# A change to a kernel

A Trainium2 kernel in Tile for eight cores. Each change is traced through the code before it is run; then its result is given, and at the end why.

## The inputs

From the reference program:

~~~python
D_MODEL = 1024
BATCH = 1
SEQ = 1024
DEPTH = 2
DEC_BATCH = 1
DEC_SEQ = 512
PAST_LEN = 128
N_META = 16
HEAD_DIM = 64
BLOCK = 128
WINDOW = 128
ROPE_THETA = 10000.0
EPS = 1e-6
NEG_INF = -1e30
A_WIDTH = D_MODEL // 2
A_HEADS = A_WIDTH // HEAD_DIM
A_KV_HEADS = A_HEADS // 4
A_GROUP = A_HEADS // A_KV_HEADS
B_WIDTH = D_MODEL - A_WIDTH
B_VDIM = 2 * HEAD_DIM
B_HEADS = B_WIDTH // B_VDIM
MIX_WIDTH = A_WIDTH + B_WIDTH
A_Q = A_HEADS * HEAD_DIM
A_KV = A_KV_HEADS * HEAD_DIM
B_QK = 2 * B_HEADS * HEAD_DIM
IN_SIZES = (A_Q, A_KV, A_KV, A_WIDTH, B_QK, B_QK, B_WIDTH, B_WIDTH)
IN_WIDTH = A_Q + 2 * A_KV + A_WIDTH + 2 * B_QK + 2 * B_WIDTH
kernel_name = 'hymba_style_window_gqa_diff_attn_encoder'
_drawn_inputs = setup_float32
def setup_float32(seed: int = 0) -> dict:
    key = jax.random.key(0)
    ks = jax.random.split(key, 14)
    f32 = jnp.float32
    return {
        'x_prompt': jax.random.normal(ks[0], (BATCH, SEQ, D_MODEL), f32),
        'x_sample': jax.random.normal(ks[1], (DEC_BATCH, DEC_SEQ, D_MODEL), f32),
        'meta_tokens': jax.random.normal(ks[2], (N_META, D_MODEL), f32),
        'w_in': jax.random.normal(ks[3], (DEPTH, D_MODEL, IN_WIDTH), f32) * D_MODEL ** -0.5,
        'w_out': jax.random.normal(ks[4], (DEPTH, MIX_WIDTH, D_MODEL), f32) * MIX_WIDTH ** -0.5,
        'pre_norm_g': 1.0 + 0.02 * jax.random.normal(ks[5], (DEPTH, D_MODEL), f32),
        'post_norm_g': 1.0 + 0.02 * jax.random.normal(ks[6], (DEPTH, D_MODEL), f32),
        'sink_logits': 0.5 * jax.random.normal(ks[7], (DEPTH, A_HEADS), f32),
        'lambda_q1': 0.1 * jax.random.normal(ks[8], (DEPTH, HEAD_DIM), f32),
        'lambda_k1': 0.1 * jax.random.normal(ks[9], (DEPTH, HEAD_DIM), f32),
        'lambda_q2': 0.1 * jax.random.normal(ks[10], (DEPTH, HEAD_DIM), f32),
        'lambda_k2': 0.1 * jax.random.normal(ks[11], (DEPTH, HEAD_DIM), f32),
        'subln_g': 1.0 + 0.02 * jax.random.normal(ks[12], (DEPTH, B_VDIM), f32),
    }
def setup_float32(seed=0):
    import zlib
    import numpy as np
    out = dict(_drawn_inputs(seed))
    spreads = {}
    factors = {}
    for name, (base, spread) in spreads.items():
        noise = np.random.default_rng([zlib.crc32(name.encode()), seed]).standard_normal(out[name].shape)
        drawn = base * np.exp(spread * noise) if base else spread * noise
        out[name] = __import__('jax').numpy.asarray(drawn.astype(out[name].dtype))
    for name, factor in factors.items():
        out[name] = (out[name] * factor).astype(out[name].dtype)
    return out
def setup_inputs():
    return {k: jnp.asarray(v).astype(jnp.bfloat16) for k, v in setup_float32(0).items()}
~~~

## The kernel

This version passes the check below. Parts that the changes do not touch are left out, as marked.

~~~python
import math
from contextlib import ExitStack
import numpy as np
import ml_dtypes
import concourse.bass as bass
from concourse import mybir
from concourse.libnrt import PhysicalAddress, get_dma_mask_from_physical, logical_to_physical_core_id
F32 = mybir.dt.float32
BF = mybir.dt.bfloat16
ALU = mybir.AluOpType
ACTF = mybir.ActivationFunctionType
AX = mybir.AxisListType
# ... lines 13 to 15 left out
T = 196
# ... lines 17 to 62 left out
def emit(tc, ins, outs, tabs, safe, flag):
    tab_d, cst_d, mm_d = tabs
    nc = tc.nc
    V, A, P, G = nc.vector, nc.scalar, nc.tensor, nc.gpsimd
# ... lines 67 to 74 left out
    with tc.sbuf_pool(name="const", bufs=1) as cp, \
# ... lines 76 to 79 left out
        def big(name):
            return pp.tile([128, 2, 512], F32, name=name, tag="big", bufs=2)
        def acc(name, dt=F32):
            return pp.tile([128, 512 if dt == F32 else 1024], dt, name=name, tag="acc", bufs=3)
        def misc(name, dt=F32):
            return pp.tile([128, 512 if dt == F32 else 1024], dt, name=name, tag="misc", bufs=1)
        A.preload_act_table_set(LOADSETS)
        with tc.manual_schedule():
            ends = {}
            def open_gather():
                ends["P"] = wp.tile([128, 8, 1024], BF, name="ea", tag="w_aq")
                ends["S"] = wp.tile([64, 8, 1024], BF, name="eb", tag="w_ag") if safe else wp.tile([128, 4, 1024], BF, name="eb", tag="w_bk")
# ... lines 92 to 169 left out
            W = {}
            def load_w(l, nm):
                off, n = w_specs[nm]
                if nm in ("aq", "ag"):
                    W[nm[1], l] = wp.tile([128, 8, 1024], BF, name=f"w_{nm}{l}", tag=f"w_{nm}")
# ... lines 175 to 196 left out
            if safe:
# ... lines 198 to 202 left out
                V.tensor_scalar(sink8[:], sinkf[:], 8.0, None, ALU.mult)
# ... lines 204 to 211 left out
            def vectors(r0, r1):
                pv = misc(f"pvec{r0}", BF)
# ... lines 214 to 235 left out
            PAs = {s: ap.tile([128, FS[s] // 16 if s == "P" else 4, 3, 128], BF, name=f"PA{s}") for s in "PS"}
            V.tensor_copy(VBs[:, 4:6, 128], vm[:])
            V.tensor_copy(VAs[:, 4:6, 64], vm[:])
            xT, hT, sq = {}, {}, {}
# ... lines 240 to 242 left out
            for s, x, n in (("S", xb, 68), ("P", xa, 128)):
                F = FS[s]
                newT(xT, "xT", s, 0), newT(hT, "hT", s, 0), newT(sq, "sq", s, 0, 1)
                pt = acc(f"ptx{s}", BF)
                ptv = pt[:, 0:8 * F].rearrange("p (c t) -> p c t", t=F)
                for c in range(8):
                    P.transpose(ptv[:, c, :], x[0:n, 128 * c:128 * c + 128], ident[0:n, 0:n])
                g_b = vec[:, 0:8].unsqueeze(2).to_broadcast([128, 8, F])
                A.activation(sq[s][:], ptv, ACTF.Square)
                V.tensor_tensor(hT[s][:], ptv, g_b, ALU.mult)
                V.tensor_copy(xT[s][:], ptv)
            def rsqrt(out, in_, n, nparts=128, tmp=None):
                t = out if tmp is None else tmp
                A.activation(t, in_, ACTF.Ln, bias=epst[0:nparts, 0:1], scale=1.0 / n)
                A.activation(out, t, ACTF.Exp, scale=-0.5)
# ... lines 258 to 261 left out
            def small_vectors():
                vectors(16, 34)
                for l in range(2):
                    V.tensor_scalar(sublns[:, l:l + 1], vec[:, 32 + l:33 + l], 1.0 - lam_init[l], None, ALU.mult)
                lprod = cp.tile([128, 2, 2, 64], F32, name="lprod")
                V.tensor_tensor(lprod[:].rearrange("p a l d -> p a (l d)"), lamv[:, 0::2, :], lamv[:, 1::2, :], ALU.mult)
                lsum = cp.tile([128, 2, 2], F32, name="lsum")
                V.tensor_reduce(lsum[:].rearrange("p a l -> p (a l)"), lprod[:].rearrange("p a l d -> p (a l) d"), AX.X, ALU.add)
                A.activation(lsum[:], lsum[:], ACTF.Exp)
# ... lines 271 to 273 left out
            for l in range(2):
                if l == 0:
                    rstd, cs, rtk, ys = {}, {}, {}, {}
                def prenorm(s, l=l):
                    F = FS[s]
                    pss = misc(f"pss{s}{l}")
# ... lines 280 to 290 left out
                    V.tensor_tensor(c2[:], tab[:, :, T0[s]:T0[s] + F], rstd[s].unsqueeze(1).to_broadcast([128, 2, F]), ALU.mult)
                    cs[s] = c2
                def proj(out, w, n, s):
                    F = FS[s]
                    for k in range(8):
                        for i in range(n):
                            P.matmul(out[:, i * F:(i + 1) * F], w[:, k, 128 * i:128 * i + 128], hT[s][:, k, :],
                                         start=(k == 0 and i == 0), stop=(k == 7), skip_group_check=True)
                    return out[:, 0:n * F].rearrange("p (i t) -> p i t", t=F)
                def rope(src, n, outf, s, name):
                    F = FS[s]
                    raw = dp.tile([128, 4, F], BF, name=name + "raw", tag="raw" + s)
                    A.activation(raw[:, 0:n, :], src, ACTF.Copy)
                    def fin():
                        t1 = dp.tile([128, 4, F], BF, name=name + "t1", tag="t1" + s)
                        t2 = dp.tile([128, 4, F], BF, name=name + "t2", tag="t2" + s)
                        pr = acc(f"{name}rot")
                        prv = pr[:, 0:n * F].rearrange("p (b t) -> p b t", t=F)
                        P.matmul(prv, rot, raw[:, 0:n, :], start=True, stop=True)
                        V.tensor_tensor(t1[:, 0:n, :], raw[:, 0:n, :], cs[s][:, 0, :].unsqueeze(1).to_broadcast([128, n, F]), ALU.mult)
                        V.tensor_tensor(t2[:, 0:n, :], prv, cs[s][:, 1, :].unsqueeze(1).to_broadcast([128, n, F]), ALU.mult)
                        return outf(t1, t2)
                    return fin
                (sndk, sndq, K, ra, rb, sbv, sav, rbv, rav, rvP), cc = opened.pop() if opened else open_collective(l)
                if True:
# ... lines 316 to 323 left out
                    def stage_kv(s):
                        t = proj(big(f"pkv{s}{l}")[:, 0, :], W["kv", l], 2 if s == "S" else 1, s)
                        F = FS[s]
                        def out_ak(t1, t2):
# ... lines 328 to 331 left out
                            if s == "S":
                                avc = dp.tile([128, F], BF, name=f"avc{l}", tag="avc", bufs=1)
                                V.tensor_tensor(avc[:], t[:, 1, :], rstd[s], ALU.mult)
# ... lines 335 to 338 left out
                    def stage_bk(s):
                        t = proj(big(f"pbk{s}{l}")[:, 0, :], W["bk", l], 4, s)
# ... lines 341 to 345 left out
                    def stage_q(s, h):
                        nm = "aq" if h == 0 else "bq"
                        t = proj(big(f"pq{h}{s}{l}")[:, 0, :], W[nm, l], 4, s)
                        def out_q(t1, t2):
                            for e in range(2):
                                r = slice(64 * e, 64 * e + 64)
                                done["q" + str(h), s] = V.tensor_tensor(sndq[s][64 * h:64 * h + 64, e::2, :], t1[r], t2[r], ALU.add)
                            r = slice(64 * h, 64 * h + 64)
                            a2a(Q["AB"[h], s][r], sndq[s][r])
                        return rope(t, 4, out_q, s, f"q{h}{s}{l}")
                    def stage_v(s):
                        t = big(f"pv{s}{l}")
                        F = FS[s]
                        if s == "S":
                            tv = proj(t[:, 0, :], W["bv", l], 4, s)
                        else:
                            for k in range(8):
                                P.matmul(t[:, 1, 0:128], hT[s][:, k, :], W["kv", l][:, k, 128:256], start=(k == 0), stop=(k == 7))
                            for k in range(8):
                                P.matmul(t[:, 0, :], hT[s][:, k, :], W["bv", l][:, k, :], start=(k == 0), stop=(k == 7))
                        def fin():
                            if s == "S":
                                V.tensor_tensor(sbv[:, 0::2, :], tv, rstd[s].unsqueeze(1).to_broadcast([128, 4, F]), ALU.mult)
                                done["v", s] = V.tensor_copy(sbv[:, 1::2, :], sbv[:, 0::2, :])
                                a2a(rbv[:], sbv[:])
                                return
                            sv = sndv[:].rearrange("p (a b) f -> p a b f", b=4)
                            avt = t[:, 1, 0:128].rearrange("p (a d) -> p a d", d=64).unsqueeze(2).to_broadcast([128, 2, 4, 64])
                            A.activation(sv[:, :, :, 129:193], avt, ACTF.Copy, scale=rtk[s])
                            bvt = t[:, 0, :].rearrange("p (a d) -> p a d", d=128)
                            A.activation(sndv[:, 0::2, 0:128], bvt, ACTF.Copy, scale=rtk[s])
                            done["v", s] = V.tensor_copy(sndv[:, 1::2, 0:128], sndv[:, 0::2, 0:128])
# ... lines 378 to 404 stand in the diff
                    def unpack(dst, src, n):
                        V.tensor_copy(dst[:, 0:512].rearrange("p (r t) -> p r t", t=64), src[0:n, :, 0:64])
                        V.tensor_copy(dst[:, 512:640].rearrange("p (r t) -> p r t", t=16), src[0:n, :, 52:68])
                    def unpack_S():
                        unpack(Kx, K["S"], 128)
                        unpack(rax, rav, 64)
                        unpack(rvx, rbv, 128)
                    def operands_S():
                        for j0, n in ((0, 4), (4, 1)):
                            pt = acc(f"pvt{l}{j0}", BF)
                            ptv = pt[:].rearrange("p (c t) -> p c t", t=256)
                            for i in range(n):
                                c = slice(128 * (j0 + i), 128 * (j0 + i) + 128)
                                P.transpose(ptv[:, i, 0:128], rvx[:, c], ident)
                                P.transpose(ptv[:, i, 128:192], rax[:, c], ident[0:64, 0:64])
                            if j0 == 0:
                                A.activation(VBs[:, 0:4, 0:128], ptv[:, :, 0:128], ACTF.Copy)
                                V.tensor_copy(VAs[:, 0:4, 0:64], ptv[:, :, 128:192])
                            else:
                                for i in range(2):
                                    V.tensor_scalar(VBs[:, 4 + i, 0:128], ptv[:, 0, 0:128], vm[:, i:i + 1], None, ALU.mult)
                                    V.tensor_scalar(VAs[:, 4 + i, 0:64], ptv[:, 0, 128:192], vm[:, i:i + 1], None, ALU.mult)
# ... lines 427 to 443 left out
                    def put(s, half, dst0, dst1, src, rl, n):
# ... lines 445 to 447 left out
                        if s == "P":
                            m = V.tensor_tensor(t[:, dst0:dst1, :], src, rlb, ALU.mult)
                        else:
                            V.tensor_tensor(t[:, 2 * dst0:2 * dst1:2, :], src[0:64], rlb[0:64], ALU.mult)
                            m = V.tensor_tensor(t[:, 2 * dst0 + 1:2 * dst1:2, :], src[64:128], rlb[64:128], ALU.mult)
# ... lines 453 to 457 left out
                    def masked(t, h, s, j):
                        nb = NB[s]
                        if h == "A" and j < nb:
# ... lines 461 to 463 left out
                            P.matmul(tw[:, 0::2, :], ident, masks, start=True, stop=False, skip_group_check=True)
                            P.matmul(tw[:, d0:d0 + b1 - b0, :], ksrc(s, j), qsrc("A", s, b0, b1), start=False, stop=True, skip_group_check=True)
# ... lines 466 to 470 left out
                    def meta_scores(out, h, s, b):
                        mk = mmask[:, int(s == "S"), :].unsqueeze(1).to_broadcast([128, 4, 128])
                        P.matmul(out, ident, mk, start=True, stop=False, skip_group_check=True)
                        P.matmul(out, ksrc(s, NB[s]), qsrc(h, s, b, b + 4), start=False, stop=True, skip_group_check=True)
                    def maxima(h, s):
                        nb = NB[s]
                        mx = dp.tile([128, 8, 128], BF, name=f"mx{h}{s}{l}", tag="yn", bufs=1)
                        V.memset(mx[:], -1e30)
# ... lines 479 to 486 stand in the diff
                        V.tensor_reduce(mq[:, 0:nb], ptv[:, 0:nb, :], AX.X, ALU.max)
                        mb = dp.tile([128, 8], BF, name=f"mb{h}{s}{l}", tag="mb")
                        if h == "A":
                            V.tensor_scalar(mq[:, 0:nb], mq[:, 0:nb], sink8[:, l:l + 1], None, ALU.max)
                        V.tensor_copy(mb[:, 0:nb], mq[:, 0:nb])
                        MB[h, s] = ap.tile([128, 8, 128], BF, name=f"MB{h}{s}{l}", tag="yP")
                        V.tensor_scalar(MB[h, s][:, 0:nb, :], mb[:, 0:nb].unsqueeze(2).to_broadcast([128, nb, 128]), -1.0, None, ALU.mult)
                        if h == "A":
                            esq[s] = dp.tile([128, 8], F32, name=f"esq{s}{l}", tag="esq")
                            A.activation(esq[s][:, 0:nb], mb[:, 0:nb], ACTF.Exp, scale=-SC, bias=sinkf[:, l:l + 1])
                    def submax(out, h, s, b):
                        if safe:
                            P.matmul(out, MB[h, s][:, b, :], ident, start=False, stop=True, skip_group_check=True)
                    def steps_A(s):
                        nb = NB[s]
                        ro = 0 if s == "P" else 8
                        so["A", s] = dp.tile([128 if s == "P" else 64, 8, 64], BF, name=f"soA{s}{l}", tag=f"soA{s}", bufs=1)
# ... lines 504 to 509 left out
                        def mm(b, lhs, rhs, stop):
                            g = b // 4
                            if g not in accs:
                                accs[g] = acc(f"oa{l}{s}{g}")
                            m = P.matmul(av(b), lhs, rhs, start=g not in first, stop=stop, skip_group_check=True)
                            first.setdefault(g, m)
                        def scores(j0):
                            if safe and j0 == 0:
                                maxima("A", s)
                            t = big(f"sa{l}{s}{j0}")
                            for i in range(2):
# ... lines 521 to 524 left out
                                P.matmul(tw[:, 0::2, :], ident, masks, start=True, stop=False, skip_group_check=True)
                                P.matmul(tw[:, d0:d0 + b1 - b0, :], ksrc(s, j), qsrc("A", s, b0, b1), start=False, stop=True, skip_group_check=True)
                                for b in range(b0, b1):
                                    submax(tw[:, d0 + b - b0, :], "A", s, b)
                            A.activation(PA[:, j0:j0 + 2].rearrange("p j d t -> p j (d t)"), t[:, :, 0:384], ACTF.Exp, scale=SC)
                        def outputs(j0):
                            for j in (j0, j0 + 1):
                                for b in range(max(j - 1, 0), min(j + 2, nb)):
                                    mm(b, PA[:, j, b - j + 1, :], vsrc("A", s, j), False)
                        def scores_m():
                            t = big(f"sam{l}{s}")
# ... lines 536 to 542 left out
                            A.activation(PAm[:], t[:, 0:ng, :].rearrange("p a t -> p (a t)"), ACTF.Exp, scale=SC)
                        def outputs_m():
                            for b in range(nb):
                                mm(b, PAm[:, b * 128:(b + 1) * 128], vsrc("A", s, nb), True)
# ... lines 547 to 557 left out
                    def steps_B(s):
# ... lines 559 to 563 left out
                        def scores(j):
                            if safe and j == 0:
                                maxima("B", s)
                            t = big(f"sb{l}{s}{j}")
# ... lines 568 to 575 left out
                            A.activation(pb[:, 0:nb * 128], t[:, 0:nb // 4, :].rearrange("p a t -> p (a t)"), ACTF.Exp, scale=SC)
                            pbs[j] = pb
                        def outputs(j):
                            for b in range(nb):
                                g, i = divmod(b, 3)
                                if j == 0 and i == 0:
                                    accs[g] = acc(f"ob{l}{s}{g}")
                                m = P.matmul(accs[g][:, 129 * i:129 * i + 129], pbs[j][:, 128 * b:128 * b + 128], vsrc("B", s, j),
                                             start=(j == 0 and i == 0), stop=(j == nb), skip_group_check=True)
# ... lines 585 to 588 left out
                                    V.reciprocal(rl, v[:, :, 128])
                                    put(s, "B", 3 * g, 3 * g + n, v[:, :, 0:128], rl, n)
                            if j == nb:
                                send_o(s, "B")
                        return [(lambda j=j: scores(j), lambda j=j: outputs(j)) for j in range(nb + 1)]
                    def pipeline(steps, extra={}):
# ... lines 595 to 602 stand in the diff
                        groups = []
                        esm = es if not safe else dp.tile([16, 4], F32, name="esm", tag="esm")
                        def safe_scores():
                            mxm = dp.tile([128, 4, 16], BF, name="mxm", tag="mxm")
                            V.memset(mxm[:], -1e30)
                            mbm = dp.tile([16, 4], BF, name="mbm", tag="mbm")
                            MBm = dp.tile([16, 4, 128], BF, name="MBm", tag="MBm")
                            for p in range(2):
                                ms = misc(f"ms{p}")
                                col = gi = 0
                                for h, w in (("B", 129), ("A", 65)):
                                    for s in "PS":
# ... lines 615 to 617 left out
                                        for j in (range(NB[s] + 1) if h == "B" else (0, NB[s])):
                                            o = ms[:, col:col + 16]
                                            mk = mmask[:, int(s == "S"), 0:16] if j == NB[s] else masks[:, 0, 112:128] if h == "A" else None
                                            if mk is not None:
                                                P.matmul(o, ident, mk, start=True, stop=False, skip_group_check=True)
                                            P.matmul(o, ksrc(s, j), qm, start=mk is None, stop=True, skip_group_check=True)
                                            if p == 0:
                                                V.tensor_tensor(mxm[:, gi, :], mxm[:, gi, :], o, ALU.max)
                                            else:
                                                P.matmul(o, MBm[:, gi, :], ident[0:16, 0:16], start=False, stop=True, skip_group_check=True)
                                            tl.append((j, col))
                                            col += 16
                                        gi += 1
                                        if p == 1:
                                            groups.append((h, w, s, tl))
                                if p == 0:
                                    pt = acc("pmxm", BF)
                                    ptv = pt[:].rearrange("p (c t) -> p c t", t=128)
                                    for gi in range(4):
                                        P.transpose(ptv[0:16, gi, :], mxm[:, gi, :], ident)
                                    mqm = dp.tile([16, 4], F32, name="mqm", tag="mqm")
                                    V.tensor_reduce(mqm[:], ptv[0:16, 0:4, :], AX.X, ALU.max)
                                    V.tensor_scalar(mqm[:, 2:4], mqm[:, 2:4], sink8[0:16, l:l + 1], None, ALU.max)
                                    V.tensor_copy(mbm[:], mqm[:])
                                    V.tensor_scalar(MBm[:], mbm[:].unsqueeze(2).to_broadcast([16, 4, 128]), -1.0, None, ALU.mult)
                                    A.activation(esm[:], mbm[:], ACTF.Exp, scale=-SC, bias=sinkf[0:16, l:l + 1])
                            A.activation(PQ[:, 0:288], ms[:, 0:288], ACTF.Exp, scale=SC)
                        def scores():
                            if safe:
                                return safe_scores()
                            ms = misc("ms")
                            col = 0
                            for h, w in (("B", 129), ("A", 65)):
                                for s in "PS":
# ... lines 652 to 654 left out
                                    for j in (range(NB[s] + 1) if h == "B" else (0, NB[s])):
                                        P.matmul(ms[:, col:col + 16], ksrc(s, j), qm, start=True, stop=True)
                                        tl.append((j, col))
                                        col += 16
                                    groups.append((h, w, s, tl))
                            A.activation(PQ[:, 0:288], ms[:, 0:288], ACTF.Exp, scale=SC)
                            for c0 in (224, 256):
                                V.tensor_tensor(PQ[:, c0:c0 + 16], PQ[:, c0:c0 + 16], keep[:, 112:128], ALU.mult)
                        def outputs():
                            sma = ap.tile([16, 2, 64], BF, name="sma")
                            smb = ap.tile([16, 2, 128], BF, name="smb")
                            mo = misc("mo")
                            off = 0
                            for gi, (h, w, s, tl) in enumerate(groups):
                                for i, (j, c0) in enumerate(tl):
# ... lines 670 to 672 left out
                            for gi, (h, w, s, tl) in enumerate(groups):
                                rl = rls[0:16, 24 + gi:25 + gi]
                                si = int(s == "S")
                                if h == "B":
                                    V.reciprocal(rl, mo[0:16, off + 128:off + 129])
                                    V.tensor_scalar(smb[:, si, :], mo[0:16, off:off + 128], rl, None, ALU.mult)
                                else:
                                    V.tensor_scalar(rl, mo[0:16, off + 64:off + 65], esm[0:16, gi:gi + 1] if safe else es[0:16, l:l + 1], None, ALU.add)
                                    V.reciprocal(rl, rl)
                                    V.tensor_scalar(sma[:, si, :], mo[0:16, off:off + 64], rl, None, ALU.mult)
# ... lines 683 to 685 left out
                        return [(scores, outputs)]
                    og = {}
                    ow = {}
                    def owner_diff(s):
                        n = FS[s] if (l == 0 or s == "P") else 64
                        b = rb[s]
# ... lines 692 to 698 stand in the diff
                        def fin():
                            V.tensor_reduce(dss[0:n], dsq[0:n], AX.X, ALU.add)
                            rsqrt(dss[0:n], dss[0:n], 128, n)
                            return lambda: V.tensor_tensor(dn[0:n], dd[0:n], dss[0:n].unsqueeze(2).to_broadcast([n, 4, 128]), ALU.mult)
                        return fin
                    def owner_TA(s):
                        n = 128
                        og[s] = dp.tile([128, 8, FS[s]], BF, name=f"og{s}{l}", tag=f"og{s}", bufs=1)
                        pt = misc(f"pta{s}{l}", BF)
                        ptv = pt[:].rearrange("p (c t) -> p c t", t=128)
                        a2 = ra[s][0:n].rearrange("p r d -> p (r d)")
                        for c in range(4):
                            P.transpose(ptv[:, c, 0:n], a2[:, 128 * c:128 * c + 128], ident[0:n, 0:n])
                        return lambda: V.tensor_tensor(og[s][:, 0:4, 0:n], ptv[:, 0:4, 0:n], gate[s][:, 0:4, 0:n], ALU.mult)
                    def owner_TB(s):
                        n = 128
                        pt = misc(f"ptb{s}{l}", BF)
                        ptv = pt[:].rearrange("p (c t) -> p c t", t=128)
                        for c in range(4):
                            P.transpose(ptv[:, c, 0:n], ow[s][0:n, c, :], ident[0:n, 0:n])
                        return lambda: V.scalar_tensor_tensor(og[s][:, 4:8, 0:n], ptv[:, 0:4, 0:n], sublns[:, l:l + 1], gate[s][:, 4:8, 0:n], ALU.mult, ALU.mult)
                    def owner_T(s):
                        n = FS[s] if (l == 0 or s == "P") else 64
                        og[s] = dp.tile([128, 8, FS[s]], BF, name=f"og{s}{l}", tag=f"og{s}", bufs=1)
                        pt = misc(f"pt{s}{l}", BF)
                        ptv = pt[:].rearrange("p (c t) -> p c t", t=128)
                        a2 = ra[s][0:n].rearrange("p r d -> p (r d)")
                        for c in range(4):
                            P.transpose(ptv[:, c, 0:n], a2[:, 128 * c:128 * c + 128], ident[0:n, 0:n])
                        for c in range(4):
                            P.transpose(ptv[:, 4 + c, 0:n], ow[s][0:n, c, :], ident[0:n, 0:n])
                        def fin():
                            V.tensor_tensor(og[s][:, 0:4, 0:n], ptv[:, 0:4, 0:n], gate[s][:, 0:4, 0:n], ALU.mult)
                            V.scalar_tensor_tensor(og[s][:, 4:8, 0:n], ptv[:, 4:8, 0:n], sublns[:, l:l + 1], gate[s][:, 4:8, 0:n], ALU.mult, ALU.mult)
                        return fin
                    class Out:
                        def __init__(self, s, l=l):
# ... lines 736 to 739 left out
                            if s == "S":
                                t = big(f"po{s}{l}")
                                self.banks = [t[:, b, 0:4 * F].rearrange("p (c t) -> p c t", t=F) for b in range(2)]
                            else:
                                self.banks = [acc(f"po{s}{l}{b}")[:].rearrange("p (c t) -> p c t", t=F) for b in range(2)]
                        def mm(self, k0, k1):
                            for k in range(k0, k1):
                                for c in range(8):
                                    P.matmul(self.banks[c // 4][:, c % 4, :], W["out", self.l][:, k, 128 * c:128 * c + 128], og[self.s][:, k, 0:self.F],
                                             start=(k == 0 and c % 4 == 0), stop=(k == 7), skip_group_check=True)
                        def evac(self):
                            for b in range(2):
                                c = slice(4 * b, 4 * b + 4)
                                g0 = 16 + 8 * self.l + 4 * b
                                A.activation(self.sq[:, c, :], self.banks[b], ACTF.Square)
                                V.tensor_tensor(self.pog[:, c, :], self.banks[b], vec[:, g0:g0 + 4].unsqueeze(2).to_broadcast([128, 4, self.F]), ALU.mult)
                        def total(self):
                            s, l, F = self.s, self.l, self.F
                            pso = misc(f"pso{s}{l}")
# ... lines 759 to 763 left out
                            return self.fin
                        def fin(self):
                            s, l, F = self.s, self.l, self.F
                            xo, x1 = xT[s], newT(xT, "xT", s, l + 1)
                            if l == 0:
                                newT(hT, "hT", s, 1), newT(sq, "sq", s, 1, 1)
                            for c in (slice(0, 4), slice(4, 8)):
                                V.tensor_tensor(self.pog[:, c, :], self.pog[:, c, :], self.rs[:].unsqueeze(1).to_broadcast([128, 4, F]), ALU.mult)
                                V.tensor_tensor(x1[:, c, 0:F], self.pog[:, c, :], xo[:, c, 0:F], ALU.add)
                                if l == 0:
                                    A.activation(sq[s][:, c, :], x1[:, c, :], ACTF.Square)
                                    V.tensor_tensor(hT[s][:, c, :], x1[:, c, :], vec[:, 8 + c.start:8 + c.stop].unsqueeze(2).to_broadcast([128, 4, F]), ALU.mult)
                    x1s = {}
                    def to_tokens(dst, s):
                        n = 128 if s == "P" else 64
                        pt = acc("x1t" + s, BF)
                        for c in range(8):
                            P.transpose(pt[0:n, 128 * c:128 * c + 128], xT[s][:, c, 0:n], ident)
                        V.tensor_copy(dst[:], pt[0:n, :])
                    def out1():
                        wo = W["out", 1]
                        ys["P"] = ap.tile([128, 1024], BF, name="yP")
                        t = [acc(f"py{h}") for h in range(2)]
                        def mms(h, k0):
                            for k in range(k0, k0 + 4):
# ... lines 789 to 791 left out
                    def out1b(t, mms, hook):
# ... lines 793 to 798 left out
                        for h in range(2):
                            A.activation(jk[:, 512 * h:512 * h + 512], t[h][:], ACTF.Square, accum_out=yss[:, h:h + 1])
                        V.tensor_tensor(yss[:, 0:1], yss[:, 0:1], yss[:, 1:2], ALU.add)
                        rsqrt(yss[:, 0:1], yss[:, 0:1], 1024)
                        def half(h):
                            c = slice(512 * h, 512 * h + 512)
                            if h == 0:
                                V.scalar_tensor_tensor(yn[:, c], t[h][:], yss[:, 0:1], pgb[:, c], ALU.mult, ALU.mult)
                                A.activation(jk[:, 512:1024], t[1][:], ACTF.Copy, scale=yss[:, 0:1])
                            else:
                                V.tensor_tensor(yn[:, c], jk[:, c], pgb[:, c], ALU.mult)
                            V.tensor_tensor(ys["P"][:, c], yn[:, c], x1s["P"][:, c], ALU.add)
                        return half
                    def run(items):
                        pend = []
                        for it in list(items) + [None] * 3:
                            new = [it() if it else None]
                            pend = [f for f in [g() for g in pend] + new if callable(f)]
                    def k_(f, *a):
                        return lambda: f(*a)
                    def with_loads(f, args, key, *loads):
                        def go():
                            g = f(*args)
                            def h():
                                r = g()
                                for nm in loads:
                                    for d in (load_wout(l) if nm == "out" else load_w(l, nm)):
                                        after(d, done[key])
                                return r
                            return h
                        return go
                    attn = steps_A("S") + steps_B("S")
# ... lines 831 to 876 stand in the diff
                        owner_TB("P")()
                        oS.evac()
                        oS.total()
                        oP.mm(4, 8)
                        oS.fin()
                        oP.evac()
                    else:
                        prenorm("S")
                        run([k_(stage_kv, "S"), k_(stage_bk, "S"), (lambda oP=oP: oP.total()), k_(stage_q, "S", 0), k_(stage_v, "S"), k_(stage_q, "S", 1)])
                        prenorm("P")
                        def q0P():
                            g = stage_q("P", 0)
                            def fin():
                                unpack_S()
                                g()
                            return fin
                        run([k_(stage_kv, "P"), k_(stage_bk, "P"), q0P, with_loads(stage_v, ("P",), ("v", "P"), "ag"), operands_S])
                        last = with_loads(stage_q, ("P", 1), ("q1", "P"), "bg")()
                        def loads1():
                            for d in load_wout(1):
# ... lines 897 to 929 stand in the diff
                        oS.evac()
                        if not safe:
                            check(cc)
                        oS.total()
                        oS.fin()
                        ys["S"] = ap.tile([64, 1024], BF, name="yS", tag="xb")
                        half = pyA(lambda: to_tokens(ys["S"], "S"))
# ... lines 937 to 947 left out
~~~

## The check

Each version is built for the chip and then run in the instruction-level simulator with its race detector on. The run must end, and the outputs must be finite and agree with the reference within bounds. A version can fail by a data race, a semaphore race, a deadlock, NaN or inf, wrong values, a read of memory that it has not written, or a refusal by the build. The simulator fills memory that was never written with NaN and refuses most reads of bytes that still belong to an earlier tile. Tile gives a tile its slot at its first write; tiles of one tag take their slots in the order in which the code first writes them, while other ready work may be reordered; a deadlock over slots is found when the kernel is built. The race detector takes semaphore waits and drains, with what follows from them, as order. Queue order serves between TensorE's matmuls and transposes, except in the row-tile case below; on another engine it does not order a compute instruction's write after an earlier compute instruction's read, whatever the distance. It also counts as data races, when nothing orders them, two engines on one PSUM bank and 32-partition quadrant, reads included; two matmuls from different row tiles of one tiling mode into one bank and quadrant; and two Pool instructions in which different Q7 cores both read or both write the same 16 partitions, the cores being counted from each operand's start partition. A wait on an engine's compute instruction covers its earlier compute instructions. Most reads of SBUF or PSUM bytes last written under another tensor's name are refused, padding included.

## Change 1, to the kernel above

~~~diff
--- before.py
+++ after.py
@@ -378,27 +378,46 @@
                             a2a(rvP[:], sndv[:])
                         return fin
                     gate = {}
-                    def stage_gate(s, h):
+                    def gate_mm(s, h, pool):
                         F = FS[s]
-                        if h == 0:
-                            gate[s] = dp.tile([128, 8, F], BF, name=f"gate{s}{l}", tag=f"gate{s}", bufs=1)
-                        t = proj(big(f"pg{h}{s}{l}")[:, 0, :], W["ag" if h == 0 else "bg", l], 4, s)
+                        box = []
+                        def piece(k0, n):
+                            if not box:
+                                box.append(pool(f"pg{h}{s}{l}"))
+                                if h == 0:
+                                    gate[s] = dp.tile([128, 8, F], BF, name=f"gate{s}{l}", tag=f"gate{s}", bufs=1)
+                            w = W["ag" if h == 0 else "bg", l]
+                            for k in range(k0, k0 + n):
+                                for i in range(4):
+                                    P.matmul(box[0][:, i * F:(i + 1) * F], w[:, k, 128 * i:128 * i + 128], hT[s][:, k, :],
+                                             start=(k == 0 and i == 0), stop=(k == 7), skip_group_check=True)
+                        n = 2 if s == "P" else 4
+                        return [lambda k0=k0: piece(k0, n) for k0 in range(0, 8, n)], box
+                    def gate_fin(s, h, box):
                         F = FS[s]
-                        def fin(split=False):
-                            z = dp.tile([128, 4, F], BF, name=f"z{s}{l}{h}", tag="z" + s)
-                            e = dp.tile([128, 4, F], F32, name=f"e{s}{l}{h}", tag="e" + s, bufs=1)
+                        z = dp.tile([128, 4, F], BF, name=f"z{s}{l}{h}", tag="z" + s)
+                        e = dp.tile([128, 4, F], F32, name=f"e{s}{l}{h}", tag="e" + s, bufs=1)
+                        sg = dp.tile([128, 4, F], BF, name=f"sg{s}{l}{h}", tag="sg" + s)
+                        def f0():
+                            t = box[0][:, 0:4 * F].rearrange("p (i t) -> p i t", t=F)
                             V.tensor_tensor(z[:], t, rstd[s].unsqueeze(1).to_broadcast([128, 4, F]), ALU.mult)
                             V.tensor_scalar(e[:], z[:], -40.0, None, ALU.max)
                             A.activation(e[:], e[:], ACTF.Exp, scale=-1.0)
+                        def f1():
                             A.activation(e[:], e[:], ACTF.Ln, bias=epst[:, 1:2])
-                            sg = dp.tile([128, 4, F], BF, name=f"sg{s}{l}{h}", tag="sg" + s)
-                            def fin1():
-                                A.activation(sg[:], e[:], ACTF.Exp, scale=-1.0)
-                                return fin2
-                            def fin2():
-                                V.tensor_tensor(gate[s][:, 4 * h:4 * h + 4, :], sg[:], z[:], ALU.mult)
-                            return fin1 if split else fin1()
-                        return fin
+                        def f2():
+                            A.activation(sg[:], e[:], ACTF.Exp, scale=-1.0)
+                        def f3():
+                            V.tensor_tensor(gate[s][:, 4 * h:4 * h + 4, :], sg[:], z[:], ALU.mult)
+                        return [f0, f1, f2, f3]
+                    def gate_steps(s, h):
+                        mm, box = gate_mm(s, h, misc)
+                        fin = []
+                        def f(i):
+                            if not fin:
+                                fin.extend(gate_fin(s, h, box))
+                            fin[i]()
+                        return mm + [lambda i=i: f(i) for i in range(4)]
                     Kx = ap.tile([128, 640], BF, name=f"Kx{l}", tag="Kx")
                     rvx = ap.tile([128, 640], BF, name=f"rvx{l}", tag="rvx")
                     rax = ap.tile([64, 640], BF, name=f"rax{l}", tag="rax")
@@ -479,8 +498,8 @@
                         for j in range(nb + 1):
                             v, b0, b1 = masked(big(f"smx{h}{s}{l}{j}"), h, s, j)
                             V.tensor_tensor(mx[:, b0:b1, :], mx[:, b0:b1, :], v, ALU.max)
-                        pt = misc(f"pmx{h}{s}{l}", BF)
-                        ptv = pt[:].rearrange("p (c t) -> p c t", t=128)
+                        pt = pp.tile([128, 2, 1024], BF, name=f"pmx{h}{s}{l}", tag="big", bufs=2)
+                        ptv = pt[:, 0, :].rearrange("p (c t) -> p c t", t=128)
                         for b in range(nb):
                             P.transpose(ptv[:, b, :], mx[:, b, :], ident)
                         mq = dp.tile([128, 8], F32, name=f"mq{h}{s}{l}", tag="mq")
@@ -595,8 +614,8 @@
                         for i in range(len(steps) + 2):
                             if i < len(steps):
                                 steps[i][0]()
-                            if i in extra:
-                                extra[i]()
+                            for f in extra.get(i, ()):
+                                f()
                             if i >= 2:
                                 steps[i - 2][1]()
                     def step_metas():
@@ -692,7 +711,10 @@
                         dd = dp.tile([128, 4, 128], F32, name=f"dd{l}{s}", tag="dd", bufs=1)
                         V.scalar_tensor_tensor(dd[0:n], b[0:n, 1::2, :], nlam[0:n, l:l + 1], b[0:n, 0::2, :], ALU.mult, ALU.add)
                         dsq = dp.tile([128, 4, 128], F32, name=f"dsq{l}{s}", tag="dsq", bufs=1)
-                        A.activation(dsq[0:n], dd[0:n], ACTF.Square)
+                        if s == "S":
+                            V.tensor_tensor(dsq[0:n], dd[0:n], dd[0:n], ALU.mult)
+                        else:
+                            A.activation(dsq[0:n], dd[0:n], ACTF.Square)
                         dss = dp.tile([128, 4], F32, name=f"dss{l}{s}", tag="dss")
                         dn = dp.tile([128, 4, 128], BF, name=f"dn{l}{s}", tag="dn")
                         ow[s] = dn
@@ -831,46 +853,52 @@
                     if l == 0:
                         prenorm("S"), prenorm("P")
                         def opS():
-                            unpack_S()
                             operands_S()
                             A.activation(es[:], sinkt[:], ACTF.Exp)
+                        last = []
+                        def q1S():
+                            unpack_S()
+                            return stage_q("S", 1)
                         run([k_(stage_kv, "S"), k_(stage_kv, "P"), k_(stage_bk, "S"), k_(stage_bk, "P"),
                              k_(stage_q, "S", 0), k_(stage_q, "P", 0), with_loads(stage_v, ("S",), ("v", "S"), "ag"), k_(stage_v, "P"),
-                             k_(stage_q, "S", 1), opS])
-                        last = with_loads(stage_q, ("P", 1), ("q1", "P"), "bg", "out")()
+                             q1S, lambda: last.append(with_loads(stage_q, ("P", 1), ("q1", "P"), "bg", "out")()), opS])
                         def loads1():
                             for nm in ("kv", "bk", "aq"):
                                 after(load_w(1, nm)[0], done["oA", "P"])
                         attn += step_metas() + steps_A("P") + steps_B("P")
-                        pend = []
-                        def gates_a():
-                            pend.append(stage_gate("S", 0))
-                            pend.append(stage_gate("P", 0))
-                            flush()
-                        def flush():
-                            pend[:] = [f for f in [g() for g in pend] if callable(f)]
-                        gp = {}
+                        extra, gp = {}, {}
+                        def put_at(i, *fs):
+                            for j, f in enumerate(fs):
+                                extra.setdefault(i + j, []).append(f)
                         def at(k, f):
                             def go():
                                 gp[k] = f()
                             return go
-                        pipeline(attn, {0: last, 1: gates_a, 3: flush, 8: small_vectors, 11: lambda: pend.append(stage_gate("S", 1)), 12: flush,
-                                        13: flush, 16: loads1, 17: at("d", lambda: owner_diff("S")()), 18: lambda: gp["d"](),
-                                        20: at("T", k_(owner_T, "S")), 21: lambda: gp["T"]()})
-                        g1 = stage_gate("P", 1)
+                        put_at(0, last[0])
+                        put_at(0, *gate_steps("P", 0))
+                        put_at(4, *gate_steps("S", 0))
+                        put_at(7, small_vectors)
+                        put_at(11, *gate_steps("S", 1))
+                        put_at(16, loads1)
+                        put_at(17, at("d", lambda: owner_diff("S")()), lambda: gp["d"](), at("T", k_(owner_T, "S")), lambda: gp["T"]())
+                        pipeline(attn, extra)
+                        mm, box = gate_mm("P", 1, acc)
+                        for f in mm:
+                            f()
+                        g1 = gate_fin("P", 1, box)
                         for nm in ("bv", "bq"):
                             after(load_w(1, nm)[0], done["oB", "P"])
                         ogA = owner_TA("P")
-                        g1 = g1(True)
+                        g1[0](), g1[1]()
                         ogA()
                         d = owner_diff("P")
                         stack.close()
                         opened.append(open_collective(1))
-                        g1 = g1()
+                        g1[2]()
                         oS = Out("S")
                         oS.mm(0, 8)
                         d = d()
-                        g1()
+                        g1[3]()
                         d()
                         oP = Out("P")
                         oP.mm(0, 4)
@@ -897,33 +925,37 @@
                                 after(d, done["oB", "S"])
                         x1s["P"] = ap.tile([128, 1024], BF, name="x1P", tag="xa")
                         attn += steps_A("P") + steps_B("P")
-                        pend = []
-                        def gates_S():
-                            pend.append(stage_gate("S", 0))
-                            pend.append(stage_gate("S", 1))
-                            flush()
-                        def flush():
-                            pend[:] = [f for f in [g() for g in pend] if callable(f)]
-                        gp = {}
+                        extra, gp = {}, {}
+                        def put_at(i, *fs):
+                            for j, f in enumerate(fs):
+                                extra.setdefault(i + j, []).append(f)
                         def at(k, f):
                             def go():
                                 gp[k] = f()
                             return go
-                        pipeline(attn, {0: last, 8: gates_S, 9: flush, 10: lambda: (flush(), loads1()), 12: lambda: to_tokens(x1s["P"], "P"),
-                                        13: at(0, k_(stage_gate, "P", 0)), 14: at(0, lambda: gp[0]()), 15: lambda: (gp[0](), at("d", lambda: owner_diff("S")())()),
-                                        16: lambda: gp["d"](), 19: lambda: owner_TA("P")(), 20: at("T", k_(owner_T, "S")),
-                                        21: lambda: gp["T"]()})
+                        put_at(0, last)
+                        put_at(1, *gate_steps("P", 0))
+                        put_at(5, *gate_steps("S", 0))
+                        put_at(7, *gate_steps("S", 1))
+                        put_at(10, loads1)
+                        put_at(12, lambda: to_tokens(x1s["P"], "P"))
+                        put_at(14, at("d", lambda: owner_diff("S")()), lambda: gp["d"]())
+                        put_at(17, at("A", k_(owner_TA, "P")), lambda: gp["A"](), at("T", k_(owner_T, "S")), lambda: gp["T"]())
+                        pipeline(attn, extra)
                         stack.close()
                         cc = open_gather()
                         eb, ea = ends["S"], ends["P"]
-                        g1 = stage_gate("P", 1)
-                        g1 = g1(True)
+                        mm, box = gate_mm("P", 1, acc)
+                        for f in mm:
+                            f()
+                        g1 = gate_fin("P", 1, box)
+                        g1[0](), g1[1]()
                         d = owner_diff("P")
-                        g1 = g1()
+                        g1[2]()
                         oS = Out("S")
                         oS.mm(0, 8)
                         d = d()
-                        g1()
+                        g1[3]()
                         d()
                         pyA = out1()
                         owner_TB("P")()
~~~

### Trace

1. Hunks in order.
   - `stage_gate` is split into `gate_mm` (matmul pieces), `gate_fin` (f0..f3) and `gate_steps`. These touch tag `misc` (1 slot, one bank) or `acc`, tags `z`, `e`, `sg` and `gate`, and `W["ag"/"bg"]`.
   - `maxima` takes its transpose tile from tag `big` instead of `misc`.
   - `pipeline` runs lists of extras.
   - `owner_diff` squares on Vector for S.
   - Layer 0: `unpack_S` moves into `q1S`, `last` is made inside `run`, and the extras get a new schedule.
   - Layer 0 and layer 1: the last P gate uses `acc`.
   - Layer 1: new extras schedule.

2. `gate_mm` arithmetic. For P, n=2 and k0 = 0, 2, 4, 6. For S, n=4 and k0 = 0, 4. With F=128 the columns run to 4*128 = 512 fp32, exactly one bank; S uses 272 columns. `start=(k == 0 and i == 0)` fires once, in the first piece. The PSUM page says that this clears the bank's bits, so i=1..3 at k=0 overwrite and k=1..7 add. Could another matmul's `start` in between clear them? The tile owns the only `misc` bank until f0 reads it, so only another `misc` tile could, and that one has to wait for the slot. The sums hold.

3. Question: does another `misc` tile need its first write while a gate still holds the slot, which could be a cycle? Layer 0 has S A (2+1 steps: 0-2), S B (3-7), metas 8, P A (9-13) and P B (14-22). In each trip the scores come first, then the extras, then outputs of i-2.
   - P gate 0: pieces at 0-3, f0 at 4.
   - S gate 0: pieces at 4, 5, f0 at 6. At trip 4 the P f0 was put in the list first, so it reads before the S piece writes.
   - `small_vectors` at 7 takes `pvec16`.
   - Metas: scores at 8 take `ms` (or `ms0`, `ms1`), outputs at 10 take `mo`.
   - S gate 1: pieces at 11, 12, f0 at 13.
   - `owner_T("S")`: writes at 19, its reader at 20.
   
   No two printed lifetimes overlap.

4. The other `misc` user would have been `maxima`, which runs at trips 0, 3, 9 and 14 when `safe`. At trip 3 P gate 0 holds the slot, and `pmx` would have waited for an f0 that is issued later. The hunk closes that: `pt = pp.tile([128, 2, 1024], BF, ... tag="big", bufs=2)`. Its size is 2*1024*2 = 4096 bytes, equal to `[128, 2, 512]` F32. `pt[:, 0, :]` takes 8 transposes of 128, which is 2048 bytes, bank 0 only. The reduce reads `ptv[:, 0:nb, :]`, all written. The `smx` tiles before it are each consumed by the `ALU.max`, so two slots rotate.

5. Layer 1: S A 0-2, S B 3-7, P A 8-12, P B 13-21.
   - P gate 0: pieces at 1-4, f0 at 5.
   - S gate 0: pieces at 5, 6, f0 at 7.
   - S gate 1: pieces at 7, 8, f0 at 9.
   - `owner_TA("P")`: 17, read at 18. `owner_T("S")`: 19, read at 20.
   
   At 5 and at 7 the f0 precedes the next gate's first piece by list order. `maxima` at 0, 3, 8 and 13 is on `big`. Clean.

6. Tag `e` has `bufs=1`, and S gates 0 and 1 overlap in layer 1. S0: f0 at 7, f1 at 8, f2 at 9, f3 at 10. S1: f0 at 9. At 9, S0's f2 (last reader of `e`) stands before S1's f0 (first writer). `z` of S0 lives to 10 while S1's is written at 9, so two slots are needed. `tag="z" + s` has no `bufs`, and neighbours in `dp` write `bufs=1` explicitly, which points to a default above one; the pool's line is left out. `sg` S0 is 9-10 and S1 is 11-12, one slot at a time. In layer 0 the S gates are far apart.

7. Who writes `gate[s]` before the readers? Layer 0: S 0:4 at 9 and S 4:8 at 16, read at 20. Layer 1: S at 10 and 12, read at 20; P 0:4 at 8, read at 18. P 4:8 is written by `g1[3]()` before `owner_TB("P")()`. In layer 0 `ogA()` runs after P 0:4 was written at 7. Each half is written first.

8. Weights. `W["ag", 0]` is loaded in `with_loads(stage_v, ("S",), ...)`, whose fin runs one item later. `W["bg", l]` is loaded when `last` finishes at trip 0; its first use is trip 11 (layer 0) or 7 (layer 1). In layer 0 `put_at(0, last[0])` is evaluated after `run`, which filled the list.

9. `q1S` calls `unpack_S()` at item 8. `run` executes the S v fin (`a2a(rbv[:], sbv[:])`) at the end of item 7, so the send is issued first; `K["S"]` and `rav` come from earlier stages. Could Vector block here across cores? Each core's S sends stand before its own unpack, so no circle forms. The P v fin behind it is only delayed. `operands_S` in `opS`, item 10, reads `rvx` and `rax` after that.

10. `big` during `run`: vS and vP hold both slots, q1S takes vS's after its fin, and q1P at item 9 has one free, since vP's fin ran at item 8. `stage_q` copies to `raw` with `A.activation` at once, so `big` is free before trip 0's scores.

11. The `acc` move. After the pipeline P B's three accumulators are read out by `put`. Gate P 1 takes one and f0 empties it before `Out("P")` takes two (layer 0), or `out1` two and `to_tokens` one (layer 1). Three slots suffice.

12. Timing of moved reads. `loads1` at 16 needs `done["oA", "P"]`: step 13's outputs run at 15. At 10 in layer 1 it needs `done["oB", "S"]`: step 7's outputs run at 9. `owner_diff("S")` at 17 or 14 follows the S send at 9; in layer 0 `nlam` follows `small_vectors` at 7. `owner_TA("P")` at 17 follows the P A outputs at 14. `gp["d"]` holds the returned lambda, called one trip later; `ow["S"]` is then complete before `owner_T`. The largest key is 20, below both loop ends (25 and 24), so every extra runs.

13. The S square: `V.tensor_tensor(dsq[0:n], dd[0:n], dd[0:n], ALU.mult)` has two SBUF inputs in one quadrant, the same product as Square. The Vector page's hang needs different start quadrants, so it does not arise.

14. Weighing. No printed line gives a slot cycle, an unwritten read or a changed value. The riskiest new access is the `misc` gate accumulator held across trips 0-4 while `maxima` runs at trip 3; the `tag="big"` line closes it. What remains is the unseen `dp` default and unseen `misc` users in omitted lines. The forecast is a pass.

Verdict before the run: it passes the check (chance of passing: 85 in 100).

### Result

The version passed the check.

## Why change 1 passed

A near version deadlocked:

~~~text
concourse.bass_interp.DeadlockException: Deadlock detected!
Tile pmxBS0_5262 (needed by I-5263, InstMatmult from kernel.py::504) is waiting for a slot of tag 'misc' of pool 'ps' (bufs=1); all of that tag's slots are held by pg0P0_5193.
If the tiles on a line above must be live at the same time, raise bufs= for their tag or give some of them another tag.
Core 0, ins I-5264, InstMatmult from kernel.py::504 deadlocked waiting for instruction I-5263, InstMatmult from kernel.py::504 to start in instruction I-5264
Core 0, ins I-5265, InstMatmult from kernel.py::504 deadlocked waiting for instruction I-5263, InstMatmult from kernel.py::504 to start in instruction I-5265
[cut]
~~~

From that version to this one:

~~~diff
--- before.py
+++ after.py
@@ -499,6 +499,6 @@
                             v, b0, b1 = masked(big(f"smx{h}{s}{l}{j}"), h, s, j)
                             V.tensor_tensor(mx[:, b0:b1, :], mx[:, b0:b1, :], v, ALU.max)
-                        pt = misc(f"pmx{h}{s}{l}", BF)
-                        ptv = pt[:].rearrange("p (c t) -> p c t", t=128)
+                        pt = pp.tile([128, 2, 1024], BF, name=f"pmx{h}{s}{l}", tag="big", bufs=2)
+                        ptv = pt[:, 0, :].rearrange("p (c t) -> p c t", t=128)
                         for b in range(nb):
                             P.transpose(ptv[:, b, :], mx[:, b, :], ident)
~~~

The place most likely to break is the `misc` slot, which has one buffer (`bufs=1`). In the first layer `put_at(0, *gate_steps("P", 0))` writes that slot at trip 0, and its reader f0 runs at trip 4.

In `pipeline` the scores of a trip come before its extras. In the safe variant the first S B scores, at trip 3, call `maxima("B", s)`. That transpose tile is therefore written while the gate's matmul pieces still hold the slot.

The line that keeps this right is `pt = pp.tile([128, 2, 1024], BF, name=f"pmx{h}{s}{l}", tag="big", bufs=2)`. The tile is 4096 bytes, the same as the `big` tiles, and each earlier `smx` tile is consumed by the `ALU.max`.

The near version kept `misc(f"pmx{h}{s}{l}", BF)`. Its message names exactly that pair: `pmxBS0_5262` waits for a slot of `misc`, held by `pg0P0_5193`. The first transpose cannot start until f0 releases the tile. The transposes, and the scores that follow them, stand ahead of the last gate piece (`k0` = 6, an extra of trip 3) in TensorE's order, so f0 is never reached.

The deciding rule comes from the message and the code: a tile gets its slot at its first write, and one slot cannot serve two live tiles.

On a chip. No chip run of this version is shown, and a pass in the simulator leaves that open.

The trace in hindsight. The forecast was right. Step 4 decided it: it found trip 3, the held slot and the line that moves `pmx` to `big`; the near version's message names the same two tiles. Step 3's trips recount correctly, but its "No two printed lifetimes overlap" covers only the tiles left in `misc`.

Step 5's trips also recount correctly, and its "`maxima` at 0, 3, 8 and 13 is on `big`" is true by the same line.

Step 6 rested on a guess at the default of `dp`, and step 14 on unseen `misc` users; the pass settles both for the build and the simulator. Step 9's order of sends across cores leans on left-out lines, and the pass shows no deadlock there.

To carry over. When a change spreads an accumulation over several pipeline trips in a one-slot PSUM tag, list every other tile of that tag first written between its first piece and its last reader, including those in the safe variant.
